# A change to a kernel

A Trainium2 kernel in Tile for eight cores. Each change is traced through the code before it is run; then its result is given, and at the end why.

## The inputs

From the reference program:

~~~python
D_MODEL = 1024
BATCH = 1
SEQ = 1024
DEPTH = 1
GRID_W = 64
CTX_LEN = 256
MIX_WIDTH = D_MODEL
POOL_WIDTH = MIX_WIDTH // 2
N_POOL_GROUPS = 4
POOL_GROUP_DIM = POOL_WIDTH // N_POOL_GROUPS
POOL_WINDOWS = (2, 4, 8, 16)
ATTN_WIDTH = MIX_WIDTH - POOL_WIDTH
N_HEADS = 8
HEAD_DIM = ATTN_WIDTH // N_HEADS
NA_KH = 8
NA_KW = 16
NA_QB = 16
NA_KB = 32
NA_NCB = GRID_W // NA_QB
D_FF = 4 * D_MODEL
N_MOD = 6
EPS = 1e-6
kernel_name = 'hybrid_pool_natten_dit_block'
_drawn_inputs = setup_float32
def setup_float32(seed: int = 0) -> dict:
    key = jax.random.key(0)
    ks = jax.random.split(key, 17)
    D = D_MODEL
    nrm = jax.random.normal
    return {
        'x': nrm(ks[0], (BATCH, SEQ, D), jnp.float32),
        'c': nrm(ks[1], (BATCH, D), jnp.float32),
        'ctx': nrm(ks[2], (BATCH, CTX_LEN, D), jnp.float32),
        'c_ctx': nrm(ks[3], (D,), jnp.float32),
        'w_mod': nrm(ks[4], (DEPTH, D, N_MOD * D), jnp.float32) * (0.5 * D ** -0.5),
        'b_mod': nrm(ks[5], (DEPTH, N_MOD * D), jnp.float32) * 0.02,
        'g_pre_mix': 1.0 + 0.1 * nrm(ks[6], (DEPTH, D), jnp.float32),
        'g_post_mix': 1.0 + 0.1 * nrm(ks[7], (DEPTH, D), jnp.float32),
        'g_pre_mlp': 1.0 + 0.1 * nrm(ks[8], (DEPTH, D), jnp.float32),
        'g_post_mlp': 1.0 + 0.1 * nrm(ks[9], (DEPTH, D), jnp.float32),
        'w_in': nrm(ks[10], (DEPTH, D, POOL_WIDTH + 3 * ATTN_WIDTH), jnp.float32) * D ** -0.5,
        'pool_w': nrm(ks[11], (DEPTH, N_POOL_GROUPS, POOL_GROUP_DIM, POOL_GROUP_DIM), jnp.float32) * POOL_GROUP_DIM ** -0.5,
        'pool_scale': 1.0 + 0.1 * nrm(ks[12], (DEPTH, POOL_WIDTH), jnp.float32),
        'rpb': 0.1 * nrm(ks[13], (DEPTH, N_HEADS, 2 * NA_KH - 1, 2 * NA_KW - 1), jnp.float32),
        'w_out': nrm(ks[14], (DEPTH, MIX_WIDTH, D), jnp.float32) * MIX_WIDTH ** -0.5,
        'w_mlp_in': nrm(ks[15], (DEPTH, D, D_FF), jnp.float32) * D ** -0.5,
        'w_mlp_out': nrm(ks[16], (DEPTH, D_FF, D), jnp.float32) * D_FF ** -0.5,
    }
def setup_float32(seed=0):
    import zlib
    import numpy as np
    out = dict(_drawn_inputs(seed))
    spreads = {}
    factors = {'rpb': 8.0}
    for name, (base, spread) in spreads.items():
        noise = np.random.default_rng([zlib.crc32(name.encode()), seed]).standard_normal(out[name].shape)
        drawn = base * np.exp(spread * noise) if base else spread * noise
        out[name] = __import__('jax').numpy.asarray(drawn.astype(out[name].dtype))
    for name, factor in factors.items():
        out[name] = (out[name] * factor).astype(out[name].dtype)
    return out
def setup_inputs():
    return {k: jnp.asarray(v).astype(jnp.bfloat16) for k, v in setup_float32(0).items()}
~~~

## The kernel

This version passes the check below.

~~~python
from concourse import mybir, bass
from concourse.replica_groups import get_cc_xor_peer_info
import numpy as np
import ml_dtypes
from contextlib import ExitStack
BF = mybir.dt.bfloat16
F32 = mybir.dt.float32
AF = mybir.ActivationFunctionType
OP = mybir.AluOpType
AX = mybir.AxisListType
BFNP = ml_dtypes.bfloat16
G8 = [list(range(8))]
NEG = -1.0e30
DBG = False
def input_shard_spec():
    return {
        "w_mlp_in": (None, None, "hbm"),
        "w_mlp_out": (None, "hbm", None),
        "rpb": (None, ("core_a", "core_b", "hbm"), None, None),
        "ctx": (None, ("core_a", "core_b", "hbm"), None),
    }
def _mask_tables():
    tok = np.arange(1024)
    row, col = tok // 64, tok % 64
    qh = np.zeros((64, 1024), np.float32)
    km = np.zeros((64, 1024), np.float32)
    for r in range(16):
        qh[r] = row == r
        rs = min(max(r - 4, 0), 8)
        km[r] = np.where((row >= rs) & (row < rs + 8), 0.0, NEG)
    grp = [0, 1, 2, 0]
    for n in range(4):
        kc0 = min(max(16 * n - 8, 0), 32)
        for qc in range(16):
            i = 16 + grp[n] * 16 + qc
            qg = 16 * n + qc
            qs = min(max(qg - 8, 0), 48)
            qh[i] += (col == qg)
            inblk = (col >= kc0) & (col < kc0 + 32)
            ok = (col >= qs) & (col < qs + 16)
            km[i] = np.where(inblk, np.where(ok, 0.0, NEG), km[i])
    qh = qh.reshape(64, 2, 8, 4, 16).transpose(0, 1, 3, 4, 2).reshape(64, 1024)
    return np.stack([qh, km]).astype(BFNP)
def _pool_tables():
    out = np.zeros((4, 128, 400), np.float32)
    for g, w in enumerate((2, 4, 8, 16)):
        lo = w // 2
        hi = w - 1 - lo
        B = np.zeros((1024, 1024), np.float32)
        for t in range(1024):
            s, e = max(t - lo, 0), min(t + hi + 1, 1024)
            B[s:e, t] = 1.0 / (e - s)
            B[t, t] -= 1.0
        out[g, :, 0:128] = B[0:128, 0:128]
        out[g, :, 128:256] = B[128:256, 128:256]
        out[g, :, 256:384] = B[896:1024, 896:1024]
        out[g, :, 384:392] = B[0:128, 128:136]
        out[g, :, 392:400] = B[256:384, 248:256]
    return out.astype(BFNP)
def kernel(tc, ins, outs):
    nc = tc.nc
    out = outs[0]
    V, S, P, T, SY = nc.vector, nc.scalar, nc.gpsimd, nc.tensor, nc.sync
    x, win, wmod = ins["x"], ins["w_in"], ins["w_mod"]
    pid = nc.partition_id()
    mask_d = nc.inline_tensor(_mask_tables(), name="mask_d")
    pool_d = nc.inline_tensor(_pool_tables(), name="pool_d")
    id_d = nc.inline_tensor(np.eye(128).astype(BFNP), name="id_d")
    def dbg(name, ap, dt=BF):
        if DBG:
            shp = [int(s) for s in ap.shape]
            d = nc.dram_tensor("dbg_" + name, shp, dt)
            SY.dma_start(out=d.ap() if hasattr(d, "ap") else d[tuple(slice(None) for _ in shp)], in_=ap)
    with tc.sbuf_pool(name="sb", bufs=1) as sb, tc.sbuf_pool(name="wk", bufs=3) as wk, ExitStack() as late_ps:
        ps1 = ExitStack()
        order = ExitStack()
        order.enter_context(tc.manual_schedule(engines={mybir.EngineType.PE, mybir.EngineType.DVE, mybir.EngineType.Activation}))
        pbig = ps1.enter_context(tc.psum_pool(name="pbig", bufs=2))
        psm = ps1.enter_context(tc.psum_pool(name="psm", bufs=4))
        def big(name):
            return pbig.tile([128, 2, 512], F32, name=name, tag="big")
        def sm(shape, dt, name):
            return psm.tile(shape, dt, name=name, tag="sm")
        def gated(i, g):
            if g is not None:
                tc.add_manual_dep(i.ins, g.ins.name, mybir.DependencyInfo(mybir.DependencyClass.Sync, mybir.DependencyReason.DATA), reason="order of the loads")
        ident = sb.tile([128, 128], BF, name="ident")
        crow = sb.tile([16, 128], BF, name="crow")
        xown = sb.tile([128, 1024], BF, name="xown")
        S.dma_start(out=crow[0:8, :], in_=ins["c"].rearrange("o (a p) -> (o a) p", p=128))
        SY.dma_start(out=xown[:], in_=x[0].rearrange("(q r t) d -> r q t d", q=4, r=8, t=32)[bass.ds(pid, 1)])
        S.dma_start(out=crow[8:16, :], in_=ins["c_ctx"].rearrange("(a p) -> a p", p=128))
        S.dma_start(out=ident[:], in_=id_d[:, :])
        wm1 = sb.tile([128, 8, 256], BF, name="wm1")
        SY.dma_start(out=wm1[:], in_=wmod[0, :, bass.ds(pid * 256, 256)].rearrange("(k p) n -> p k n", p=128))
        cown = sb.tile([32, 1024], BF, name="cown")
        SY.dma_start(out=cown[:], in_=ins["ctx"][0])
        vrow = sb.tile([84, 128], BF, name="vrow")
        SY.dma_start(out=vrow[0:48, :], in_=ins["b_mod"].rearrange("o (a p) -> (o a) p", p=128))
        SY.dma_start(out=vrow[48:56, :], in_=ins["g_pre_mix"].rearrange("o (a p) -> (o a) p", p=128))
        Esb = sb.tile([23, 64], BF, name="Esb")
        V.memset(Esb[:], 0.0)
        SY.dma_start(out=Esb[4:19, 16:47], in_=ins["rpb"][0, 0])
        wi = sb.tile([128, 8, 256], BF, name="wi")
        for i, base in enumerate((512, 0, 1024, 1536)):
            SY.dma_start(out=wi[:, :, 64 * i:64 * i + 64],
                         in_=win[0, :, bass.ds(pid * 64 + base, 64)].rearrange("(k p) n -> p k n", p=128))
        Ed = nc.dram_tensor("Ed", [23, 64], BF)
        Td = nc.dram_tensor("Td", [48, 736], BF)
        SY.dma_start(out=Ed[:, :], in_=Esb[:])
        for i, nm in enumerate(("g_post_mix", "g_pre_mlp", "g_post_mlp")):
            SY.dma_start(out=vrow[56 + 8 * i:64 + 8 * i, :], in_=ins[nm].rearrange("o (a p) -> (o a) p", p=128))
        SY.dma_start(out=vrow[80:84, :], in_=ins["pool_scale"].rearrange("o (a p) -> (o a) p", p=128))
        nhalf = sb.tile([128, 1], F32, name="nhalf")
        P.memset(nhalf[:], -0.5)
        epsb = sb.tile([128, 1], F32, name="epsb")
        P.memset(epsb[:], 1e-6)
        warm = sb.tile([128, 1], F32, name="warm")
        S.activation(warm[:], epsb[:], AF.Exp)
        kTc = sb.tile([128, 256], BF, name="kTc")
        P.memset(kTc[64:128, :], 0.0)
        def rstd_of(ss, n, name):
            b_ = sb.tile([n, 2], F32, name=name + "_b")
            V.tensor_scalar(b_[:, 0:1], ss[:, 0:1], 1.0 / 1024, 1e-6, OP.mult, OP.add)
            V.scalar_tensor_tensor(b_[:, 1:2], ss[:, 1:2], 1.0 / 1024, b_[:, 0:1], OP.mult, OP.add)
            rs = sb.tile([n, 1], F32, name=name + "_rs")
            P.tensor_tensor(rs[:], b_[:, 1:2], nhalf[0:n, :], OP.pow)
            return rs
        def sumsq(src, n, name):
            ss = sb.tile([n, 2], F32, name=name + "_ss")
            jk = sb.tile([128, 2, 512], BF, name=name + "_jk", tag="jk")
            S.activation(jk[0:n, 0, :], src[:, 0:512], AF.Square, accum_out=ss[:, 0:1])
            V.scalar_tensor_tensor(jk[0:n, 1, :], src[:, 512:1024], 1.0, src[:, 512:1024], OP.mult, OP.mult, accum_out=ss[:, 1:2])
            return ss
        hot = sb.tile([128, 512], BF, name="hot", tag="yr")
        V.memset(hot[:], 1.0)
        phot = big("phot")
        def heat(n):
            for _ in range(n):
                T.matmul(phot[:, 0, :], lhsT=hot[:, 0:128], rhs=hot[:], start=True, stop=True)
        heat(5)
        pt = sm([128, 16], BF, "p_sil")
        T.transpose(pt[:], crow[:], ident[0:16, 0:16])
        heat(5)
        cf = sb.tile([128, 16], F32, name="cf")
        V.tensor_copy(cf[:], pt[:])
        cneg = sb.tile([128, 16], F32, name="cneg")
        V.tensor_scalar(cneg[:], cf[:], -1.0, 80.0, OP.mult, OP.min)
        cex = sb.tile([128, 16], F32, name="cex")
        S.activation(cex[:], cneg[:], AF.Exp)
        xss = sumsq(xown, 128, "nx")
        rx = rstd_of(xss, 128, "nx")
        V.tensor_scalar(cex[:], cex[:], 1.0, None, OP.add)
        V.reciprocal(cex[:], cex[:])
        sT = sb.tile([128, 2, 8], BF, name="sT")
        V.tensor_tensor(sT[:].rearrange("p a b -> p (a b)"), cex[:], cf[:], OP.mult)
        m1 = sb.tile([128, 4], F32, name="m1")
        m1all = sb.tile([128, 8, 4], F32, name="m1all")
        pm1 = sm([128, 2, 2], F32, "p_m1")
        for j in range(2):
            for k in range(8):
                T.matmul(pm1[:, j, :], lhsT=wm1[:, k, 128 * j:128 * j + 128], rhs=sT[:, :, k], start=(k == 0), stop=(k == 7))
        S.activation(m1[:], pm1[:].rearrange("p a b -> p (a b)"), AF.Copy)
        xn = sb.tile([128, 1024], BF, name="xn", tag="xa")
        V.tensor_scalar(xn[:], xown[:], rx[:, 0:1], None, OP.mult)
        xs = sb.tile([128, 4, 8, 32], BF, name="xs")
        for hf in range(2):
            p = sm([128, 8, 64], BF, "p_x")
            for k in range(8):
                T.transpose(p[:, k, :], xn[64 * hf:64 * hf + 64, 128 * k:128 * k + 128], ident[64 * hf:64 * hf + 64, 64 * hf:64 * hf + 64])
            for s_ in range(2):
                if hf == 0:
                    V.tensor_copy(xs[:, s_, :, :], p[:, :, 32 * s_:32 * s_ + 32])
                else:
                    gx = S.activation(xs[:, 2 + s_, :, :], p[:, :, 32 * s_:32 * s_ + 32], AF.Copy)
        vec = sb.tile([128, 84], F32, name="vec")
        pv = sm([128, 56], BF, "p_v")
        T.transpose(pv[:], vrow[0:56, :], ident[0:56, 0:56])
        V.tensor_copy(vec[:, 0:56], pv[:])
        heat(12)
        css = sumsq(cown, 32, "nc")
        rc = rstd_of(css, 32, "nc")
        xT = sb.tile([128, 4, 8, 8, 32], BF, name="xT", tag="xg")
        cT = sb.tile([128, 8, 8, 32], BF, name="cT")
        cs = sb.tile([128, 8, 32], BF, name="cs")
        qT = sb.tile([128, 1024], BF, name="qT")
        kT = sb.tile([128, 1024], BF, name="kT")
        for t, o in enumerate((15, 7, -1)):
            SY.dma_start(
                out=bass.AP(Td[:, :].tensor, t * 16 * 736, [[32, 23], [736, 16], [1, 32]]),
                in_=bass.AP(Ed[:, :].tensor, 16 + o, [[64, 23], [-1, 16], [1, 32]]))
        gated(SY.dma_start(out=qT[64:128, :], in_=mask_d[0, :, :]), gx)
        gated(SY.dma_start(out=kT[64:128, :], in_=mask_d[1, :, :]), gx)
        bias = sb.tile([128, 2, 3, 384], BF, name="bias")
        for a in range(2):
            for t in range(3):
                SY.dma_start(out=bias[:, a, t, :],
                             in_=bass.AP(Td[:, :].tensor, t * 16 * 736 + (11, 7)[a] * 32,
                                         [[736, 16], [-32, 8], [1, 384]]))
        ptab = sb.tile([128, 400], BF, name="ptab")
        with tc.collective(replica_groups=G8, shared_outs=[m1all[:], xT[:, 0], xT[:, 1], xT[:, 2], xT[:, 3], cT[:]], sems=6) as cc:
            cc.remote_dma_broadcast_einops(m1all[:], m1[:], remote_sem=cc.sems[0], repeat="R p f -> S p R f")
            for q in range(4):
                cc.remote_dma_broadcast_einops(xT[:, q].rearrange("p r k t -> p r (k t)"), xs[:, q].rearrange("p k t -> p (k t)"),
                                               remote_sem=cc.sems[1 + q], repeat="R p f -> S p R f")
            cc.wait_inc(cc.sems[0], 16, acquire=[m1all[:]])
            mm = sb.tile([128, 16, 2], F32, name="mm")
            V.tensor_tensor(mm[:], m1all[:].rearrange("p r (j v) -> p (r j) v", v=2),
                            vec[:, 0:16].rearrange("p (a o) -> p a o", o=1).to_broadcast([128, 16, 2]), OP.add)
            av = sb.tile([128, 8, 2], F32, name="av")
            V.scalar_tensor_tensor(av[:], mm[:, 8:16, :], 1.0,
                                   vec[:, 48:56].rearrange("p (a o) -> p a o", o=1).to_broadcast([128, 8, 2]), OP.add, OP.mult)
            wa = sb.tile([128, 8, 256], BF, name="wa")
            wc = sb.tile([128, 8, 128], BF, name="wc")
            for k in range(8):
                if k % 3 == 2:
                    S.activation(wa[:, k, :], wi[:, k, :], AF.Copy, scale=av[:, k, 0:1])
                else:
                    V.tensor_scalar(wa[:, k, :], wi[:, k, :], av[:, k, 0:1], None, OP.mult)
                if k == 0:
                    shb = sb.tile([128, 8, 2], BF, name="shb")
                    V.tensor_copy(shb[:], mm[:, 0:8, :])
            cn = sb.tile([32, 1024], BF, name="cn")
            V.tensor_scalar(cn[:], cown[:], rc[:, 0:1], None, OP.mult)
            psh = sm([128, 3], F32, "p_sh")
            for c_, (lo, vv) in enumerate(((0, 0), (128, 0), (128, 1))):
                for k in range(8):
                    T.matmul(psh[:, c_:c_ + 1], lhsT=wi[:, k, lo:lo + 128], rhs=shb[:, k, vv:vv + 1], start=(k == 0), stop=(k == 7))
            shf = sb.tile([128, 3], F32, name="shf")
            V.tensor_copy(shf[:], psh[:])
            for k in range(8):
                if k % 2:
                    S.activation(wc[:, k, :], wi[:, k, 128:256], AF.Copy, scale=av[:, k, 1:2])
                else:
                    P.tensor_scalar(wc[:, k, :], wi[:, k, 128:256], av[:, k, 1:2], None, OP.mult)
            for q in range(4):
                cc.wait_inc(cc.sems[1 + q], 16, acquire=[xT[:, q]])
            uT = sb.tile([128, 1024], BF, name="uT")
            vn = sb.tile([128, 4, 16, 32], BF, name="vn")
            VU = sb.tile([128, 4, 6, 64], BF, name="VU")
            Vc = sb.tile([128, 2, 64], BF, name="Vc")
            vTc = sb.tile([128, 256], BF, name="vTc")
            pps = {}
            def projB(q):
                pB = sm([128, 256], F32, "projB")
                for k in range(8):
                    T.matmul(pB[:], lhsT=wa[:, k, 128:256], rhs=xT[:, q, :, k, :], start=(k == 0), stop=(k == 7))
                S.activation(kT[0:64, 256 * q:256 * q + 256], pB[0:64, :], AF.Identity, bias=shf[0:64, 1:2])
                pv_ = pB[64:128, :]
                S.activation(vn[64:128, 0::3, 4 * q:4 * q + 4, :], pv_.rearrange("p (r n c) -> p n r c", n=2, c=32), AF.Identity, bias=shf[64:128, 1:2])
                for n in (1, 2):
                    S.activation(vn[64:128, n, 4 * q:4 * q + 4, :], pv_.rearrange("p (r c) -> p r c", c=64)[:, :, 16 * n - 8:16 * n + 24],
                                 AF.Identity, bias=shf[64:128, 1:2])
            def projA(q):
                pA = sm([128, 256], F32, "projA")
                for k in range(8):
                    T.matmul(pA[:], lhsT=wa[:, k, 0:128], rhs=xT[:, q, :, k, :], start=(k == 0), stop=(k == 7))
                V.tensor_scalar(qT[0:64, :].rearrange("p (a c r) -> p a r c", a=2, r=8)[:, q // 2, 4 * (q % 2):4 * (q % 2) + 4, :],
                                pA[0:64, :].rearrange("p (r c) -> p r c", c=64), shf[0:64, 0:1], 0.125, OP.add, OP.mult)
                V.tensor_scalar(uT[64:128, 256 * q:256 * q + 256], pA[64:128, :], shf[64:128, 0:1], None, OP.add)
            def trans(q):
                p = sm([128, 6, 64], BF, "p_vu")
                for n in range(4):
                    T.transpose(p[:, n, :], vn[64:128, n, 4 * q:4 * q + 4, :].rearrange("p a b -> p (a b)"), ident[64:128, 64:128])
                for b in range(2):
                    T.transpose(p[:, 4 + b, :], uT[64:128, 256 * q + 128 * b:256 * q + 128 * b + 128], ident[64:128, 64:128])
                V.tensor_copy(VU[:, q], p[:])
            projB(0)
            projA(0)
            p = sm([128, 8, 32], BF, "p_cx")
            for k in range(8):
                T.transpose(p[:, k, :], cn[:, 128 * k:128 * k + 128], ident[0:32, 0:32])
            V.tensor_copy(cs[:], p[:])
            cc.remote_dma_broadcast_einops(cT[:].rearrange("p r k t -> p r (k t)"), cs[:].rearrange("p k t -> p (k t)"),
                                           remote_sem=cc.sems[5], repeat="R p f -> S p R f")
            cc.wait_inc(cc.sems[5], 16, acquire=[cT[:]])
            projB(1)
            projA(1)
            trans(0)
            projB(2)
            projA(2)
            trans(1)
        gated(SY.dma_start(out=ptab[:], in_=pool_d[bass.ds(pid // 2, 1), :, :].rearrange("a p n -> p (a n)")), gx)
        wm2 = sb.tile([128, 8, 512], BF, name="wm2", tag="wa8")
        for k in range(4):
            gated(SY.dma_start(out=wm2[:, 2 * k:2 * k + 2, :],
                               in_=wmod[0, 256 * k:256 * k + 256, bass.ds(pid * 512 + 2048, 512)].rearrange("(k p) n -> p k n", p=128)), gx)
        pw = sb.tile([64, 8, 128], BF, name="pw")
        gated(SY.dma_start(out=pw[:], in_=ins["pool_w"][0].rearrange("g (h c) d -> c (g h) d", h=2)), gx)
        wo = sb.tile([128, 8, 1024], BF, name="wo")
        for k in range(4):
            gated(SY.dma_start(out=wo[:, 2 * k:2 * k + 2, :], in_=ins["w_out"][0, 256 * k:256 * k + 256, :].rearrange("(k p) n -> p k n", p=128)), gx)
        xres = sb.tile([128, 1024], BF, name="xres")
        xv = x[0].rearrange("(a r n q) d -> a n q r d", a=2, r=8, n=4, q=16)
        gated(SY.dma_start(out=xres[:], in_=xv[bass.ds(pid // 4, 1), bass.ds(pid % 4, 1)]), gx)
        pc = sm([128, 256], F32, "p_c")
        for k in range(8):
            T.matmul(pc[:], lhsT=wc[:, k, :], rhs=cT[:, :, k, :], start=(k == 0), stop=(k == 7))
        S.activation(kTc[0:64, :], pc[0:64, :], AF.Identity, bias=shf[0:64, 2:3])
        S.activation(vTc[64:128, :], pc[64:128, :], AF.Identity, bias=shf[64:128, 2:3])
        trans(2)
        def ctxV():
            p = sm([128, 2, 64], BF, "p_vc")
            T.transpose(p[:, 0, :], vTc[64:128, 64:192], ident[64:128, 64:128])
            T.transpose(p[0:64, 1, :], vTc[64:128, 0:64], ident[64:128, 64:128])
            T.transpose(p[64:128, 1, :], vTc[64:128, 192:256], ident[64:128, 64:128])
            V.tensor_copy(Vc[:], p[:])
        send = sb.tile([64, 8, 128], BF, name="send")
        dsend = sb.tile([64, 8, 128], BF, name="dsend")
        def pool_d_(a):
            p = sm([64, 512], F32, "p_d")
            ub = lambda b: VU[:, b // 2, 4 + b % 2, :]
            for bl in range(4):
                b = 4 * a + bl
                t0 = 0 if b == 0 else (256 if b == 7 else 128)
                T.matmul(p[:, 128 * bl:128 * bl + 128], lhsT=ub(b), rhs=ptab[:, t0:t0 + 128], start=True, stop=False)
                if b > 0:
                    T.matmul(p[:, 128 * bl:128 * bl + 8], lhsT=ub(b - 1), rhs=ptab[:, 384:392], start=False, stop=(b == 7))
                if b < 7:
                    T.matmul(p[:, 128 * bl + 120:128 * bl + 128], lhsT=ub(b + 1), rhs=ptab[:, 392:400], start=False, stop=True)
            return V.tensor_copy(dsend[:, 4 * a:4 * a + 4, :].rearrange("p n (q r) -> p n q r", r=8),
                                 p[:].rearrange("p (r n q) -> p n q r", r=8, n=4))
        drecv = sb.tile([64, 8, 128], BF, name="drecv")
        recv = sb.tile([64, 8, 128], BF, name="recv")
        m2 = sb.tile([128, 4], F32, name="m2")
        m2all = sb.tile([128, 8, 4], F32, name="m2all")
        mv = sb.tile([128, 32], F32, name="mv")
        gg = sb.tile([128, 3, 8], BF, name="gg")
        GG = sb.tile([128, 3, 1024], BF, name="GG")
        Gd = nc.dram_tensor("Gd", [24, 128], BF)
        def mod2():
            pv2 = sm([128, 84], BF, "p_v2")
            T.transpose(pv2[:], vrow[:], ident[0:84, 0:84])
            V.tensor_copy(vec[:, 56:84], pv2[:, 56:84])
            pm2 = sm([128, 4], F32, "p_m2")
            for j in range(4):
                for k in range(8):
                    T.matmul(pm2[:, j:j + 1], lhsT=wm2[:, k, 128 * j:128 * j + 128], rhs=sT[:, 0, k:k + 1], start=(k == 0), stop=(k == 7))
            V.tensor_copy(m2[:], pm2[:])
        def exchange1():
            with tc.collective(replica_groups=G8, shared_outs=[m2all[:]], sems=1) as cc:
                cc.remote_dma_broadcast_einops(m2all[:], m2[:], remote_sem=cc.sems[0], repeat="R p f -> S p R f")
                cc.wait_inc(cc.sems[0], 16, acquire=[m2all[:]])
        def exchange2():
            with tc.collective(replica_groups=G8, shared_outs=[drecv[:]], sems=1) as cc:
                cc.remote_dma_broadcast_einops(drecv[:], dsend[:], remote_sem=cc.sems[0], rearrange="R p S f -> S p R f")
                cc.wait_inc(cc.sems[0], 16, acquire=[drecv[:]])
        def loadG(i, g=None):
            gated(SY.dma_start(out=GG[:, i, :], in_=bass.AP(Gd[:, :].tensor, 1024 * i, [[0, 128], [1, 1024]])), g)
        def gains():
            V.tensor_tensor(mv[:], m2all[:].rearrange("p r j -> p (r j)"), vec[:, 16:48], OP.add)
            V.tensor_tensor(gg[:, 0, :], mv[:, 0:8], vec[:, 56:64], OP.mult)
            V.scalar_tensor_tensor(gg[:, 1, :], mv[:, 16:24], 1.0, vec[:, 64:72], OP.add, OP.mult)
            V.tensor_tensor(gg[:, 2, :], mv[:, 24:32], vec[:, 72:80], OP.mult)
            pg = sm([24, 128], BF, "p_gg")
            T.transpose(pg[:], gg[:].rearrange("p a b -> p (a b)"), ident[:])
            grow = sb.tile([24, 128], BF, name="grow")
            V.tensor_copy(grow[:], pg[:])
            SY.dma_start(out=Gd[:, :], in_=grow[:])
            for i in range(2):
                loadG(i)
        gat = sb.tile([128, 8, 2, 512], BF, name="gat", tag="xg")
        for j in range(8):
            P.memset(gat[:, j, :], 0.0)
        W1 = sb.tile([128, 8, 8, 256], BF, name="W1")
        W2 = sb.tile([128, 16, 1024], BF, name="W2")
        def loadW1(c_, g):
            gated(SY.dma_start(out=W1[:, c_], in_=ins["w_mlp_in"][0, :, 256 * c_:256 * c_ + 256].rearrange("(k p) n -> p k n", p=128)), g)
        def loadW2(k, g):
            gated(SY.dma_start(out=W2[:, 2 * k:2 * k + 2, :],
                               in_=ins["w_mlp_out"][0, 256 * k:256 * k + 256, :].rearrange("(k p) n -> p k n", p=128)), g)
        qv = qT[:].rearrange("p (a n t) -> p a n t", a=2, n=4)
        kv = kT[:].rearrange("p (r c) -> p r c", c=64)
        KC0 = (0, 8, 24, 32)
        SC, PR, SU, RI, PTP, PO, OB = {}, {}, {}, {}, {}, {}, {}
        def qk(j):
            a, n = j // 4, j % 4
            t = (0, 1, 1, 2)[n]
            k0 = 4 * a
            lq = qv[:, a, n]
            sc = SC[j] = big("sc")
            kk = lambda r0, r1: kv[:, k0 + r0:k0 + r1, KC0[n]:KC0[n] + 32]
            T.matmul(sc[:, 0, 0:256], lhsT=lq, rhs=kk(0, 8), start=True, stop=False)
            T.matmul(sc[:, 0, 0:256], lhsT=ident[:], rhs=bias[:, a, t, 0:256], start=False, stop=True)
            T.matmul(sc[:, 0, 256:320], lhsT=lq, rhs=kTc[:, 0:64], start=True, stop=True)
            T.matmul(sc[:, 1, 0:128], lhsT=lq, rhs=kk(8, 12), start=True, stop=False)
            T.matmul(sc[:, 1, 0:128], lhsT=ident[:], rhs=bias[:, a, t, 256:384], start=False, stop=True)
            T.matmul(sc[:, 1, 128:320], lhsT=lq, rhs=kTc[:, 64:256], start=True, stop=True)
            if j >= 2:
                for i in range(2):
                    T.matmul(sc[:, i, 320:512], lhsT=ident[:], rhs=qT[:, 0:192], start=True, stop=True)
        def soft(j):
            mx = wk.tile([128, 1], F32, name="mx", tag="mx")
            V.tensor_reduce(mx[:], SC[j][:, :, 0:320], AX.XY, OP.max, negate=True)
            pr = PR[j] = wk.tile([128, 2, 320], BF, name="pr", tag="pr")
            su = SU[j] = wk.tile([128, 1], F32, name="su", tag="su")
            return S.activation(pr[:], SC[j][:, :, 0:320], AF.Exp, bias=mx[:, 0:1], accum_out=su[:, 0:1])
        def ptr(j):
            pr = PR[j]
            ptp = PTP[j] = sm([128, 5, 128], BF, "ptp")
            T.transpose(ptp[:, 0, :], pr[:, 0, 0:128], ident[:])
            T.transpose(ptp[:, 1, :], pr[:, 0, 128:256], ident[:])
            T.transpose(ptp[:, 2, :], pr[:, 1, 0:128], ident[:])
            T.transpose(ptp[:, 3, :], pr[:, 1, 128:256], ident[:])
            T.transpose(ptp[0:64, 4, :], pr[:, 0, 256:320], ident[:])
            T.transpose(ptp[64:128, 4, :], pr[:, 1, 256:320], ident[:])
        def pvm(j):
            a, n = j // 4, j % 4
            pT = wk.tile([128, 5, 128], BF, name="pT", tag="pT")
            V.tensor_copy(pT[:], PTP[j][:])
            po = PO[j] = sm([128, 64], F32, "p_o")
            vch = [VU[:, a, n, :], VU[:, a + 1, n, :], VU[:, a + 2, n, :], Vc[:, 0, :], Vc[:, 1, :]]
            for i in range(5):
                T.matmul(po[:], lhsT=pT[:, i, :], rhs=vch[i], start=(i == 0), stop=(i == 4))
        def obm(j):
            ob = OB[j] = wk.tile([128, 64], BF, name="ob", tag="ob")
            S.activation(ob[:], PO[j][:], AF.Copy, scale=RI[j][:, 0:1])
        def otr(j):
            pot = sm([64, 128], F32, "p_ot")
            T.matmul(pot[:], lhsT=OB[j][:], rhs=ident[:], start=True, stop=True)
            return S.activation(send[:, j, :], pot[:], AF.Copy)
        def rec(j):
            ri = RI[j] = wk.tile([128, 1], F32, name="ri", tag="ri")
            V.reciprocal(ri[:], SU[j][:])
        mixT = sb.tile([128, 8, 128], BF, name="mixT")
        pmx = []
        def wo_pool(hf):
            for k in range(4):
                T.matmul(pmx[hf][:], lhsT=mixT[:, k, :], rhs=wo[:, k, 512 * hf:512 * hf + 512], start=(k == 0), stop=False)
        for j in range(10):
            if j < 8:
                qk(j)
            if j == 1:
                projB(3)
                ctxV()
            if j == 2:
                projA(3)
            if 1 <= j <= 8:
                ptr(j - 1)
            if j == 8:
                pmx.append(pbig.tile([128, 512], F32, name="pmx", tag="big"))
                wo_pool(0)
            if j >= 3:
                obm(j - 3)
            if 2 <= j <= 9:
                pvm(j - 2)
            if j < 8:
                gs = soft(j)
                if 2 <= j < 5:
                    loadW1(j - 2, gs)
            if 1 <= j <= 8:
                rec(j - 1)
            if j == 2:
                mod2()
            if j == 3:
                trans(3)
                pool_d_(0)
                exchange1()
            if j == 4:
                pool_d_(1)
                exchange2()
            if j >= 3:
                otr(j - 3)
            if j == 5:
                gains()
            if j == 7:
                py = sm([128, 4, 128], F32, "p_y")
                for g in range(4):
                    for h in range(2):
                        T.matmul(py[:, g, :], lhsT=pw[:, 2 * g + h, :], rhs=drecv[:, 2 * g + h, :], start=(h == 0), stop=(h == 1))
                for g in range(4):
                    S.activation(mixT[:, g, :], py[:, g, :], AF.Copy, scale=vec[:, 80 + g:81 + g])
        obm(7)
        gl = otr(7)
        pmx.append(pbig.tile([128, 512], F32, name="pmx", tag="big"))
        wo_pool(1)
        phot = sm([128, 512], F32, "phot2")
        for _ in range(4):
            T.matmul(phot[:], lhsT=ident[:], rhs=wo[:, 0, 0:512], start=True, stop=True)
        with tc.collective(replica_groups=G8, shared_outs=[recv[:]], sems=1) as cc:
            cc.remote_dma_broadcast_einops(recv[:], send[:], remote_sem=cc.sems[0], rearrange="R p S f -> S p R f")
            cc.wait_inc(cc.sems[0], 16, acquire=[recv[:]])
        rv2 = recv[:].rearrange("p (g h) t -> p h g t", h=2)
        V.tensor_copy(mixT[0:64, 4:8, :], rv2[:, 0])
        gate = V.tensor_copy(mixT[64:128, 4:8, :], rv2[:, 1])
        loadG(2, gate)
        for c_ in range(3, 6):
            loadW1(c_, gate)
        for hf in range(2):
            for k in range(4, 8):
                T.matmul(pmx[hf][:], lhsT=mixT[:, k, :], rhs=wo[:, k, 512 * hf:512 * hf + 512], start=False, stop=(k == 7))
        warm2 = sb.tile([128, 1], F32, name="warm2")
        tc.add_manual_dep(S.activation(warm2[:], nhalf[:], AF.Sqrt, scale=-1.0).ins, gl.ins.name,
                          mybir.DependencyInfo(mybir.DependencyClass.NoSync, mybir.DependencyReason.DATA), reason="table after the last exp")
        def sd_of(ssb, b_, name):
            sd = sb.tile([128, 1], F32, name=name + "_sd")
            S.activation(sd[:], ssb, AF.Sqrt, scale=1.0 / 1024, bias=b_[:, 0:1])
            return sd
        def b_of(ssa, name):
            b_ = sb.tile([128, 1], F32, name=name + "_b")
            V.tensor_scalar(b_[:], ssa, 1.0 / 1024, 1e-6, OP.mult, OP.add)
            return b_
        def recip(sd, name):
            rs = sb.tile([128, 1], F32, name=name + "_rs")
            V.reciprocal(rs[:], sd[:])
            return rs
        def post(ps, resid, Grow, dst, name):
            ss = sb.tile([128, 2], F32, name=name + "_ss")
            jk = sb.tile([128, 2, 512], BF, name=name + "_jk", tag="jk")
            yg = sb.tile([128, 2, 512], BF, name=name + "_yg", tag="t1")
            S.activation(jk[:, 0, :], ps[0][:], AF.Square, accum_out=ss[:, 0:1])
            V.tensor_tensor(yg[:, 0, :], ps[0][:], Grow[:, 0:512], OP.mult)
            b_ = b_of(ss[:, 0:1], name)
            S.activation(jk[:, 1, :], ps[1][:], AF.Square, accum_out=ss[:, 1:2])
            rs = recip(sd_of(ss[:, 1:2], b_, name), name)
            yr = sb.tile([128, 512], BF, name=name + "_yr", tag="yr")
            S.activation(yr[:], ps[1][:], AF.Copy, scale=rs[:, 0:1])
            V.scalar_tensor_tensor(dst[:, 0:512], yg[:, 0, :], rs[:, 0:1], resid[:, 0:512], OP.mult, OP.add)
            V.tensor_tensor(yg[:, 1, :], yr[:], Grow[:, 512:1024], OP.mult)
            return V.tensor_tensor(dst[:, 512:1024], yg[:, 1, :], resid[:, 512:1024], OP.add)
        x1 = sb.tile([128, 1024], BF, name="x1")
        h2 = sb.tile([128, 2, 8, 129], BF, name="h2")
        V.tensor_copy(h2[:, 0, :, 128], mv[:, 8:16])
        post(pmx, xres, GG[:, 0, :], x1, "pm")
        ss2 = sb.tile([128, 2], F32, name="n2_ss")
        jk2 = sb.tile([128, 2, 512], BF, name="n2_jk", tag="jk")
        S.activation(jk2[:, 0, :], x1[:, 0:512], AF.Square, accum_out=ss2[:, 0:1])
        xa = sb.tile([128, 1024], BF, name="xa", tag="xa")
        hn = sb.tile([128, 1024], BF, name="hn")
        P.tensor_tensor(xa[:, 512:1024], x1[:, 512:1024], GG[:, 1, 512:1024], OP.mult)
        V.scalar_tensor_tensor(jk2[:, 1, :], x1[:, 512:1024], 1.0, x1[:, 512:1024], OP.mult, OP.mult, accum_out=ss2[:, 1:2])
        b2 = b_of(ss2[:, 0:1], "n2")
        V.tensor_tensor(xa[:, 0:512], x1[:, 0:512], GG[:, 1, 0:512], OP.mult)
        r2 = recip(sd_of(ss2[:, 1:2], b2, "n2"), "n2")
        for hf in range(2):
            V.tensor_scalar(hn[:, 512 * hf:512 * hf + 512], xa[:, 512 * hf:512 * hf + 512], r2[:, 0:1], None, OP.mult)
        for hf in range(2):
            p = sm([128, 4, 128], BF, "p_h2")
            for k in range(4):
                T.transpose(p[:, k, :], hn[:, 512 * hf + 128 * k:512 * hf + 128 * k + 128], ident[:])
            if hf == 0:
                S.activation(h2[:, 0, 0:4, 0:128], p[:], AF.Copy)
            else:
                V.tensor_copy(h2[:, 0, 4:8, 0:128], p[:])
        order.close()
        ps1.close()
        pz = late_ps.enter_context(tc.psum_pool(name="pz", bufs=8, reuse_waits="tile"))
        def z(shape, dt, name):
            return pz.tile(shape, dt, name=name, tag="z")
        def pair(cc, dst, src, sem):
            for arm in tc.SwitchCoreId([mybir.EngineType.Pool], n=128):
                p = get_cc_xor_peer_info(arm.logical, 1)
                cc.remote_dma(dst, src, remote_sem=sem, pid=p.peer_pid, routing_id=p.peer_routing_id, dma_engine_mask=p.peer_dma_mask)
        ypr = sb.tile([128, 1024], BF, name="ypr")
        ysd = sb.tile([128, 1024], BF, name="ysd")
        fin = sb.tile([128, 2, 512], BF, name="fin")
        with tc.collective(replica_groups=G8, shared_outs=[h2[:, 1], ypr[:], gat[:]], sems=16) as cc:
            pair(cc, h2[:, 1].rearrange("p a b -> p (a b)"), h2[:, 0].rearrange("p a b -> p (a b)"), cc.sems[0])
            cc.wait_inc(cc.sems[0], 16, acquire=[h2[:, 1]])
            act = sb.tile([128, 16, 2, 128], BF, name="act", tag="wa8")
            NOWN = 4
            gtile = sb.tile([128, 1], BF, name="gtile")
            gw = V.tensor_copy(gtile[:], h2[:, 1, 0, 0:1])
            for c_ in range(6, 8):
                loadW1(c_, gw)
            for k in range(8):
                loadW2(k, gw)
            def mlp1(m, lo, hi):
                w = lambda k: W1[:, m // 2, k, 128 * (m % 2):128 * (m % 2) + 128]
                ph = z([128, 2, 129], F32, "p_h")
                for k in range(8):
                    T.matmul(ph[:, 0:hi - lo, :], lhsT=w(k), rhs=h2[:, lo:hi, k, :], start=(k == 0), stop=(k == 7))
                rl = wk.tile([128, 2, 128], BF, name="rl", tag="rl")
                sp = wk.tile([128, 1], F32, name="sp", tag="sp")
                V.tensor_copy(sp[:], ph[:, 0, 128:129])
                S.activation(rl[:, 0:hi - lo, :], ph[:, 0:hi - lo, 0:128], AF.Relu, bias=sp[:, 0:1])
                V.tensor_tensor(act[:, m, lo:hi, :], rl[:, 0:hi - lo, :], rl[:, 0:hi - lo, :], OP.mult)
            for m in range(NOWN):
                mlp1(m, 0, 1)
            for m in range(NOWN, 16):
                mlp1(m, 0, 2)
            for m in range(NOWN):
                mlp1(m, 1, 2)
            pq = [z([128, 512], F32, "mlp2") for _ in range(2)]
            for hf in range(2):
                for m in range(16):
                    T.matmul(pq[hf][:], lhsT=act[:, m, 1, :], rhs=W2[:, m, 512 * hf:512 * hf + 512], start=(m == 0), stop=(m == 15))
            V.tensor_copy(ysd[:, 0:512], pq[0][:])
            S.activation(ysd[:, 512:1024], pq[1][:], AF.Copy)
            pair(cc, ypr[:], ysd[:], cc.sems[1])
            cc.wait_inc(cc.sems[1], 16, acquire=[ypr[:]])
            cols = ((0, 512), (512, 768), (768, 1024))
            py_ = [z([128, 512], F32, "mlp2o") for _ in cols]
            Gy = GG[:, 2, :]
            ssy = sb.tile([128, 3], F32, name="py_ss")
            jky = sb.tile([128, 2, 512], BF, name="py_jk", tag="jk")
            yg = sb.tile([128, 1024], BF, name="py_yg", tag="t1")
            bsum = sb.tile([128, 1], F32, name="py_b1")
            for i, (lo, hi) in enumerate(cols):
                pb = py_[i][:, 0:hi - lo]
                for m in range(16):
                    T.matmul(pb, lhsT=act[:, m, 0, :], rhs=W2[:, m, lo:hi], start=(m == 0), stop=(m == 15))
                    if m == 13:
                        T.matmul(pb, lhsT=ident[:], rhs=ypr[:, lo:hi], start=False, stop=False)
                S.activation(jky[:, 0, 0:hi - lo], pb, AF.Square, accum_out=ssy[:, i:i + 1])
                if i < 2:
                    V.tensor_tensor(yg[:, lo:hi], pb, Gy[:, lo:hi], OP.mult)
                if i == 1:
                    b0 = b_of(ssy[:, 0:1], "py")
                    V.scalar_tensor_tensor(bsum[:], ssy[:, 1:2], 1.0 / 1024, b0[:], OP.mult, OP.add)
            rs = recip(sd_of(ssy[:, 2:3], bsum, "py"), "py")
            yr = sb.tile([128, 512], BF, name="py_yr", tag="yr")
            S.activation(yr[:, 0:256], yg[:, 512:768], AF.Copy, scale=rs[:, 0:1])
            S.activation(yr[:, 256:512], py_[2][:, 0:256], AF.Copy, scale=rs[:, 0:1])
            V.scalar_tensor_tensor(fin[:, 0, :], yg[:, 0:512], rs[:, 0:1], x1[:, 0:512], OP.mult, OP.add)
            V.tensor_tensor(fin[:, 1, 0:256], yr[:, 0:256], x1[:, 512:768], OP.add)
            V.tensor_tensor(yg[:, 768:1024], yr[:, 256:512], Gy[:, 768:1024], OP.mult)
            V.tensor_tensor(fin[:, 1, 256:512], yg[:, 768:1024], x1[:, 768:1024], OP.add)
            for arm in tc.SwitchCoreId([mybir.EngineType.Pool], n=128):
                r = arm.logical % 8
                if r == 0:
                    for q in range(1, 8):
                        rr = get_cc_xor_peer_info(arm.logical - r + q, q)
                        for h in range(2):
                            cc.wait_inc(cc.sems[2 * q + h], bin(rr.peer_dma_mask).count("1"), acquire=[gat[:, q, h, :]])
                else:
                    p = get_cc_xor_peer_info(arm.logical, r)
                    for h in range(2):
                        cc.remote_dma(gat[:, r, h, :], fin[:, h, :], remote_sem=cc.sems[2 * r + h], pid=p.peer_pid, routing_id=p.peer_routing_id, dma_engine_mask=p.peer_dma_mask)
        ov = out[0].rearrange("(a r n q) d -> a n q r d", a=2, r=8, n=4, q=16)
        for j in range(8):
            src = fin[:] if j == 0 else gat[:, j]
            SY.dma_start(out=ov[j // 4, j % 4], in_=src.rearrange("p h f -> p (h f)"))
~~~

## The check

Each version is built for the chip and then run in the instruction-level simulator with its race detector on. The run must end, and the outputs must be finite and agree with the reference within bounds. A version can fail by a data race, a semaphore race, a deadlock, NaN or inf, wrong values, a read of memory that it has not written, or a refusal by the build. The simulator fills memory that was never written with NaN and refuses most reads of bytes that still belong to an earlier tile. Tile gives a tile its slot at its first write; tiles of one tag take their slots in the order in which the code first writes them, while other ready work may be reordered; a deadlock over slots is found when the kernel is built.

## Change 1, to the kernel above

~~~diff
--- before.py
+++ after.py
@@ -337,14 +337,12 @@
                 for k in range(8):
                     T.matmul(pm2[:, j:j + 1], lhsT=wm2[:, k, 128 * j:128 * j + 128], rhs=sT[:, 0, k:k + 1], start=(k == 0), stop=(k == 7))
             V.tensor_copy(m2[:], pm2[:])
-        def exchange1():
-            with tc.collective(replica_groups=G8, shared_outs=[m2all[:]], sems=1) as cc:
+        def exchange():
+            with tc.collective(replica_groups=G8, shared_outs=[m2all[:], drecv[:]], sems=2) as cc:
                 cc.remote_dma_broadcast_einops(m2all[:], m2[:], remote_sem=cc.sems[0], repeat="R p f -> S p R f")
+                cc.remote_dma_broadcast_einops(drecv[:], dsend[:], remote_sem=cc.sems[1], rearrange="R p S f -> S p R f")
                 cc.wait_inc(cc.sems[0], 16, acquire=[m2all[:]])
-        def exchange2():
-            with tc.collective(replica_groups=G8, shared_outs=[drecv[:]], sems=1) as cc:
-                cc.remote_dma_broadcast_einops(drecv[:], dsend[:], remote_sem=cc.sems[0], rearrange="R p S f -> S p R f")
-                cc.wait_inc(cc.sems[0], 16, acquire=[drecv[:]])
+                cc.wait_inc(cc.sems[1], 16, acquire=[drecv[:]])
         def loadG(i, g=None):
             gated(SY.dma_start(out=GG[:, i, :], in_=bass.AP(Gd[:, :].tensor, 1024 * i, [[0, 128], [1, 1024]])), g)
         def gains():
@@ -372,7 +370,8 @@
         qv = qT[:].rearrange("p (a n t) -> p a n t", a=2, n=4)
         kv = kT[:].rearrange("p (r c) -> p r c", c=64)
         KC0 = (0, 8, 24, 32)
-        SC, PR, SU, RI, PTP, PO, OB = {}, {}, {}, {}, {}, {}, {}
+        MX = {}
+        SC, PR, SU, RI, PTP, PO, OB, PT = {}, {}, {}, {}, {}, {}, {}, {}
         def qk(j):
             a, n = j // 4, j % 4
             t = (0, 1, 1, 2)[n]
@@ -387,11 +386,12 @@
             T.matmul(sc[:, 1, 0:128], lhsT=ident[:], rhs=bias[:, a, t, 256:384], start=False, stop=True)
             T.matmul(sc[:, 1, 128:320], lhsT=lq, rhs=kTc[:, 64:256], start=True, stop=True)
             if j >= 2:
-                for i in range(2):
-                    T.matmul(sc[:, i, 320:512], lhsT=ident[:], rhs=qT[:, 0:192], start=True, stop=True)
+                T.matmul(sc[:, 1, 320:512], lhsT=ident[:], rhs=qT[:, 0:192], start=True, stop=True)
+        def maxm(j):
+            mx = MX[j] = wk.tile([128, 1], F32, name="mx", tag="mx")
+            V.tensor_reduce(mx[:], SC[j][:, :, 0:320], AX.XY, OP.max, negate=True)
         def soft(j):
-            mx = wk.tile([128, 1], F32, name="mx", tag="mx")
-            V.tensor_reduce(mx[:], SC[j][:, :, 0:320], AX.XY, OP.max, negate=True)
+            mx = MX[j]
             pr = PR[j] = wk.tile([128, 2, 320], BF, name="pr", tag="pr")
             su = SU[j] = wk.tile([128, 1], F32, name="su", tag="su")
             return S.activation(pr[:], SC[j][:, :, 0:320], AF.Exp, bias=mx[:, 0:1], accum_out=su[:, 0:1])
@@ -406,12 +406,14 @@
             T.transpose(ptp[64:128, 4, :], pr[:, 1, 256:320], ident[:])
         def pvm(j):
             a, n = j // 4, j % 4
-            pT = wk.tile([128, 5, 128], BF, name="pT", tag="pT")
-            V.tensor_copy(pT[:], PTP[j][:])
+            pT = PT[j]
             po = PO[j] = sm([128, 64], F32, "p_o")
             vch = [VU[:, a, n, :], VU[:, a + 1, n, :], VU[:, a + 2, n, :], Vc[:, 0, :], Vc[:, 1, :]]
             for i in range(5):
                 T.matmul(po[:], lhsT=pT[:, i, :], rhs=vch[i], start=(i == 0), stop=(i == 4))
+        def ptc(j):
+            pT = PT[j] = wk.tile([128, 5, 128], BF, name="pT", tag="pT")
+            V.tensor_copy(pT[:], PTP[j][:])
         def obm(j):
             ob = OB[j] = wk.tile([128, 64], BF, name="ob", tag="ob")
             S.activation(ob[:], PO[j][:], AF.Copy, scale=RI[j][:, 0:1])
@@ -424,56 +426,64 @@
             V.reciprocal(ri[:], SU[j][:])
         mixT = sb.tile([128, 8, 128], BF, name="mixT")
         pmx = []
-        def wo_pool(hf):
-            for k in range(4):
+        def wo_pool(hf, k0, k1):
+            if k0 == 0:
+                pmx.append(pbig.tile([128, 512], F32, name="pmx", tag="big"))
+            for k in range(k0, k1):
                 T.matmul(pmx[hf][:], lhsT=mixT[:, k, :], rhs=wo[:, k, 512 * hf:512 * hf + 512], start=(k == 0), stop=False)
-        for j in range(10):
-            if j < 8:
-                qk(j)
+        for j in range(8):
+            qk(j)
+            maxm(j)
+            if j >= 3:
+                otr(j - 3)
+            if j >= 2:
+                pvm(j - 2)
+                obm(j - 2)
             if j == 1:
+                ctxV()
                 projB(3)
-                ctxV()
             if j == 2:
-                projA(3)
-            if 1 <= j <= 8:
-                ptr(j - 1)
-            if j == 8:
-                pmx.append(pbig.tile([128, 512], F32, name="pmx", tag="big"))
-                wo_pool(0)
-            if j >= 3:
-                obm(j - 3)
-            if 2 <= j <= 9:
-                pvm(j - 2)
-            if j < 8:
-                gs = soft(j)
-                if 2 <= j < 5:
-                    loadW1(j - 2, gs)
-            if 1 <= j <= 8:
-                rec(j - 1)
-            if j == 2:
+                trans(3)
+            if j == 3:
                 mod2()
-            if j == 3:
-                trans(3)
-                pool_d_(0)
-                exchange1()
             if j == 4:
                 pool_d_(1)
-                exchange2()
-            if j >= 3:
-                otr(j - 3)
-            if j == 5:
-                gains()
+                exchange()
             if j == 7:
                 py = sm([128, 4, 128], F32, "p_y")
                 for g in range(4):
                     for h in range(2):
                         T.matmul(py[:, g, :], lhsT=pw[:, 2 * g + h, :], rhs=drecv[:, 2 * g + h, :], start=(h == 0), stop=(h == 1))
-                for g in range(4):
-                    S.activation(mixT[:, g, :], py[:, g, :], AF.Copy, scale=vec[:, 80 + g:81 + g])
+            if j >= 1:
+                ptr(j - 1)
+                rec(j - 1)
+                ptc(j - 1)
+            if j == 2:
+                projA(3)
+            if j == 3:
+                pool_d_(0)
+            if j == 6:
+                gains()
+            gs = soft(j)
+            if 2 <= j < 5:
+                loadW1(j - 2, gs)
+        for g in range(2):
+            V.tensor_scalar(mixT[:, g, :], py[:, g, :], vec[:, 80 + g:81 + g], None, OP.mult)
+        for g in range(2, 4):
+            S.activation(mixT[:, g, :], py[:, g, :], AF.Copy, scale=vec[:, 80 + g:81 + g])
+        otr(5)
+        pvm(6)
+        obm(6)
+        ptr(7)
+        rec(7)
+        ptc(7)
+        otr(6)
+        wo_pool(0, 0, 2)
+        pvm(7)
         obm(7)
+        wo_pool(0, 2, 4)
         gl = otr(7)
-        pmx.append(pbig.tile([128, 512], F32, name="pmx", tag="big"))
-        wo_pool(1)
+        wo_pool(1, 0, 4)
         phot = sm([128, 512], F32, "phot2")
         for _ in range(4):
             T.matmul(phot[:], lhsT=ident[:], rhs=wo[:, 0, 0:512], start=True, stop=True)
~~~

### Trace

1. The diff, hunk by hunk.
- `exchange1` and `exchange2` become one `exchange` with `sems=2`, sharing `m2all` and `drecv`.
- New dictionaries `MX` and `PT`.
- `qk` drops the filler matmul into `sc[:, 0, 320:512]`. The maximum moves from `soft` to `maxm` (tag `mx`).
- The copy into `pT` moves from `pvm` to `ptc` (tag `pT`).
- `wo_pool` takes `k0, k1` and allocates `pmx` (tag `big`) itself at `k0 == 0`.
- The loop shrinks to `range(8)` and is reordered: `otr`, `pvm`, `obm` move before `ptr`; `obm(j - 2)` replaces `obm(j - 3)`; `trans(3)` moves to j=2, `mod2` to 3, `gains` to 6, with `projA(3)` and `pool_d_(0)` placed after `ptr`. A tail finishes j = 5, 6 and 7, and two `mixT` evacuations become `V.tensor_scalar`.

2. `exchange`. `m2` is written by `V.tensor_copy(m2[:], pm2[:])` in `mod2` at j=3. `dsend[:, 0:4, :]` comes from `pool_d_(0)` late in j=3 and `dsend[:, 4:8, :]` from `pool_d_(1)` in j=4, just before `exchange()`. Could one wait be met by the other transfer? `m2all` uses `cc.sems[0]` and `drecv` uses `cc.sems[1]`, each waited to 16 with its own `acquire`. The semaphores are separate, which is the rule the Trainium skill's DMA page gives for transfers in flight together. The readers, `gains()` at j=6 and the `py` matmuls at j=7, come later in the code. This closes.

3. `qk` filler. Does a reader use `sc[:, 0, 320:512]`? `maxm` and `soft` both read `SC[j][:, :, 0:320]`. The surviving filler writes only 320:512 of bank 1, with `start=True`, after the groups in that bank have stopped. The PSUM page says such a start clears bits, not data, and no later accumulation follows into those scores. This closes.

4. `big` slots: two slots of two banks. At j=0 `SC[0]` takes one and at j=1 `SC[1]` the other. At j=2 `qk(2)` needs the slot of `SC[0]`, whose last reader `soft(0)` ended trip 0. At j=7, `SC[7]` takes the slot of `SC[5]`, released by `soft(5)`. In the tail the first `pmx` takes the slot of `SC[6]` and the second that of `SC[7]`; `soft(6)` and `soft(7)` both precede. No cycle.

5. `sm` slots: four. j=1 uses `p_vc`, `projB`, `ptp` 0. j=2 uses `p_o` 0, `p_vu`, `ptp` 1, `projA`. j=3 uses `p_ot`, `p_o` 1, `p_v2`, `p_m2`, `ptp` 2, `p_d`. Each is followed by its evacuation in the same trip, before the next tile needing its slot can be stuck behind it. Only `p_y` outlives its trip: it is written at j=7, `ptp` 6 follows on another slot, and its four evacuations come first after the loop. Then `p_ot` 5, `p_o` 6, `ptp` 7, `p_ot` 6, `p_o` 7, `p_ot` 7, `phot2` are each consumed in order. No cycle over slots.

6. `wk` tags with three buffers. `mx` j is written by `maxm(j)` and read by `soft(j)` in the same trip. `pr` j is read by `ptr(j)` one trip later. `RI[j]` is written by `rec(j)` in trip j+1 and read by `obm(j)` in trip j+2, so `RI[0]` (j=1) precedes `obm(0)` (j=2). `PT[0]` is set at j=1 and read by `pvm(0)` at j=2. `OB[0]` is set at j=2 and read by `otr(0)` at j=3. In the tail, `otr(5)` reads `OB[5]`, set at j=7; `pvm(6)` reads `PT[6]`, set at j=7; `ptc(7)` precedes `pvm(7)`. All names exist before use.

7. `trans(3)` at j=2. Who writes what it reads? With q=3 its first loop reads `vn[64:128, n, 12:16, :]`, for n=0..3, written by the three activations of `projB(3)` at j=1. That half closes. Its second loop reads `uT[64:128, 256 * q + 128 * b:256 * q + 128 * b + 128]`, that is columns 768:896 and 896:1024. The only writer of `uT` is `V.tensor_scalar(uT[64:128, 256 * q:256 * q + 256], pA[64:128, :], ...)` in `projA(q)`. Before the loop, `projA(0)`, `projA(1)` and `projA(2)` fill columns 0:768. `projA(3)` fills 768:1024.

8. Order in trip 2: `qk(2)`, `maxm(2)`, `pvm(0)`, `obm(0)`, `trans(3)`, `ptr(1)`, `rec(1)`, `ptc(1)`, then `if j == 2: projA(3)`. So `trans(3)` is written before `projA(3)`. Before the change `projA(3)` was at j=2 and `trans(3)` at j=3.

9. Could the scheduler save this by running `projA(3)` first? Dependencies follow the order of tracing: the transposes read these columns, then `projA(3)` writes them, so the edge is a write after a read that holds the writer back. PE, DVE and Activation are also under `manual_schedule`, so PE meets the two `T.transpose(p[:, 4 + b, :], uT[...])` first. The deferral is not repaired by a second `trans(3)`: none exists.

10. Could those bytes hold anything valid? `uT` is allocated once in `sb` under its own name with no shared tag, and no memset touches it. Its columns 768:1024 on partitions 64 to 127 have never been written in this kernel, so the simulator holds NaN there. The tile does own its slot, since its first write was `projA(0)`; the build therefore has no evident reason to refuse.

11. Propagation, if the read itself were let pass: `V.tensor_copy(VU[:, q], p[:])` puts NaN into `VU[:, 3, 4:6, :]`. `pool_d_(1)` uses `ub(6)` and `ub(7)` from `VU[:, 3, 4 + b % 2, :]`, so `dsend[:, 4:8, :]`, then `drecv`, `mixT` and the output become NaN. `pool_d_(0)` reaches at most `ub(4)`, which is `VU[:, 2, 4]`, and stays clean.

12. Other moves. `VU[:, 3, 0:4]`, needed by `pvm(4)` at j=6 or later through `a + 2`, comes from the valid `vn`. `qT` for queries 768:1024 is written by `projA(3)` at j=2; the half a=1 is read from `qk(4)`, and the filler reads `qT[:, 0:192]`, which lies in the a=0 half. `vec[:, 80:84]` is written in `mod2` at j=3, before the `mixT` scalings. `V.tensor_scalar` takes one PSUM input, `py`, and writes SBUF, which is legal. `wo_pool(0, 0, 2)` and `(0, 2, 4)` start only at k=0, and the later loop adds k=4..7 with `start=False`; nothing else starts in that bank in between.

13. Weighing. The collective, slots and accumulation close. One fault is certain on every schedule and on every core: the transposes in `trans(3)` read `uT[64:128, 768:1024]` before its only writer, `projA(3)`. It is met as a read of never-written memory; NaN further on would be its consequence, and a checker could name it by that instead. The forecast is a failure by an unwritten read.

Verdict before the run: it reads memory that it has not written, or goes out of bounds (chance of passing: 3 in 100).

### Result

The version produced NaN or inf.

~~~text
concourse.bass_interp.WorkerFailure: Worker process crashed during simulation: 1 (exit code 1), 2 (exit code 1), 3 (exit code 1), 4 (exit code 1), 5 (exit code 1), 6 (exit code 1), 8 (exit code 1)
Worker 1 raised bass_rust.NonfiniteError: p_vu_569 has 16384 nan elements, 33.33333333333333%
(The other workers' errors are in this exception's `raised`, and on stderr.)
~~~

## Trying a fix

Steps 7 and 8 found it. Worker 1's `p_vu_569` has 128 * 6 * 64 = 49152 elements; its 16384 NaN are blocks 4 and 5, 128 * 2 * 64, one third, from unwritten `uT`. `trans(3)` has to follow `projA(3)`; the start of trip 3 suffices.

~~~diff
--- before.py
+++ after.py
@@ -443,7 +443,6 @@
                 ctxV()
                 projB(3)
-            if j == 2:
+            if j == 3:
                 trans(3)
-            if j == 3:
                 mod2()
             if j == 4:
~~~

`projA(3)` at the end of trip 2 now fills `uT[64:128, 768:1024]` before `trans(3)` reads it. `VU[:, 3]` is first needed by `pool_d_(1)` in trip 4 and by `pvm(4)` in trip 6, so both still follow. Trip 3 gains one `sm` tile, evacuated at once, so four slots suffice. The remaining risk is a fault that the early crash hid, in the merged collective or in the tail; neither shows one in the code. Chance of passing: 90 in 100.

The patched version passed the check.

The pass confirms that `trans(3)` after `projA(3)` removes the fault and that the merged `exchange` and the tail hold in the simulator; the patched version was not run on a chip. It cures the fault and gives up only the earlier place of `trans(3)` in trip 2. `projA(3)` could instead move above `trans(3)` in trip 2, untested.

## Why change 1 failed

The deciding rule is Tile's: a dependency follows the order in which the code writes the accesses, so a write placed after a read waits for it and never feeds it. Before the change `projA(3)` stood at `j == 2` and `trans(3)` at `j == 3`, which made the transposes wait for their data.

On a chip (not run) the transposes would take whatever bytes lie there. `pool_d_(1)` sends them on through `VU[:, 3, 4:6]`, `dsend`, `drecv` and `mixT` into the output, and no later line rewrites `VU[:, 3]`, so the result would be wrong there too.

The trace in hindsight. The forecast of failure and its cause were right; steps 7 and 8 decided it.

Step 13 is false on how the fault is met: "It is met as a read of never-written memory". The message is a `NonfiniteError`. Step 13 also allowed for that report, and step 10 named the NaN fill.

`ub(4)` as `VU[:, 2, 4]` in step 11 holds on a recount. The result settles step 9: nothing moved `projA(3)` ahead of the transposes. The clean findings on the collective and `mixT` are supported by the patched version, which keeps those lines and passes in the simulator. For the slots it gives the same support outside trips 2 and 3, where the order of the `sm` tiles differs: `p_vu` moves from trip 2 to trip 3, between `p_o` 1 and `p_v2`, while `p_d` of `pool_d_(0)` stays in trip 3. Step 5 also lists `phot2` among the tiles that are consumed, but no line reads `phot2`; the slip changes nothing.

To carry over. When a software-pipelined loop is reordered, list for each moved helper every tile slice it reads and confirm that each slice's producer is called earlier; here `trans(3)` had two producers, `projB(3)` and `projA(3)`, and only `projB(3)` was still called ahead of it.
